# A change to a kernel

A Trainium2 kernel in Tile. Each change is traced through the code before it is run; then its result is given, and at the end why.

## The inputs

From the reference program:

~~~python
D_MODEL = 1024
BATCH = 1
SEQ = 256
DEPTH = 2
MIX_WIDTH = D_MODEL
N_HEADS = 8
QK_NOPE_DIM = 64
QK_ROPE_DIM = 32
V_HEAD_DIM = 64
Q_LORA_RANK = 384
KV_LORA_RANK = 256
ATTN_WIDTH = N_HEADS * V_HEAD_DIM
ROPE_THETA = 10000.0
Q_BLOCK = 128
CONV_WIDTH = MIX_WIDTH - ATTN_WIDTH
CONV_GROUPS = 8
CONV_K = 3
PROJ_SPLITS = (Q_LORA_RANK, KV_LORA_RANK, QK_ROPE_DIM, CONV_WIDTH, CONV_WIDTH, CONV_WIDTH)
PROJ_WIDTH = sum(PROJ_SPLITS)
D_FF = 2816
FFN_RESIDUAL = 0.5
N_MOD = 9
EPS = 1e-6
kernel_name = "hybrid_mla_shortconv_macaron_adaln"
_drawn_inputs = setup_inputs
def setup_inputs(seed: int = 0) -> dict:
    key = jax.random.key(seed)
    ks = iter(jax.random.split(key, 32))
    L, D = DEPTH, D_MODEL
    def nrm(shape, scale):
        return jax.random.normal(next(ks), shape, jnp.float32) * scale
    def gain(shape):
        return 1.0 + nrm(shape, 0.05)
    x = nrm((BATCH, SEQ, D), 1.0)
    c = nrm((BATCH, D), 1.0)
    offset = jax.random.randint(next(ks), (BATCH, 1), 0, 4096, dtype=jnp.int32)
    positions = offset + jnp.arange(SEQ, dtype=jnp.int32)[None, :]
    return {
        "x": x, "c": c, "positions": positions,
        "w_ada": nrm((L, D, N_MOD * D), 0.3 * D ** -0.5),
        "b_ada": nrm((L, N_MOD * D), 0.01),
        "ffn1_norm": gain((L, D)),
        "ffn1_w_gu": nrm((L, D, 2 * D_FF), D ** -0.5),
        "ffn1_w_down": nrm((L, D_FF, D), D_FF ** -0.5),
        "mix_norm": gain((L, D)),
        "w_in": nrm((L, D, PROJ_WIDTH), D ** -0.5),
        "q_a_norm": gain((L, Q_LORA_RANK)),
        "w_uq": nrm((L, Q_LORA_RANK, N_HEADS * (QK_NOPE_DIM + QK_ROPE_DIM)), Q_LORA_RANK ** -0.5),
        "kv_a_norm": gain((L, KV_LORA_RANK)),
        "w_ukv": nrm((L, KV_LORA_RANK, N_HEADS * (QK_NOPE_DIM + V_HEAD_DIM)), KV_LORA_RANK ** -0.5),
        "conv_w": nrm((L, CONV_K, CONV_WIDTH), CONV_K ** -0.5),
        "attn_out_norm": gain((L, ATTN_WIDTH)),
        "conv_out_norm": gain((L, CONV_WIDTH)),
        "w_o": nrm((L, MIX_WIDTH, D), MIX_WIDTH ** -0.5),
        "ffn2_norm": gain((L, D)),
        "ffn2_w_gu": nrm((L, D, 2 * D_FF), D ** -0.5),
        "ffn2_w_down": nrm((L, D_FF, D), D_FF ** -0.5),
        "final_norm": gain((D,)),
    }
def setup_inputs(seed=0):
    import zlib
    import numpy as np
    out = dict(_drawn_inputs(seed))
    spreads = {}
    factors = {'q_a_norm': 2.984, 'ffn2_norm': 2.702}
    for name, (base, spread) in spreads.items():
        noise = np.random.default_rng([zlib.crc32(name.encode()), seed]).standard_normal(out[name].shape)
        drawn = base * np.exp(spread * noise) if base else spread * noise
        out[name] = __import__('jax').numpy.asarray(drawn.astype(out[name].dtype))
    for name, factor in factors.items():
        out[name] = (out[name] * factor).astype(out[name].dtype)
    return out
~~~

## The kernel

This version passes the check below. Parts that the changes do not touch are left out, as marked.

~~~python
import math
from contextlib import ExitStack
from fractions import Fraction
import numpy as np
import concourse.bass as bass
import concourse.tile as tile
from concourse import mybir
from concourse._compat import with_exitstack
F32 = mybir.dt.float32
F32R = mybir.dt.float32r
I32 = mybir.dt.int32
AF = mybir.ActivationFunctionType
ALU = mybir.AluOpType
AX = mybir.AxisListType
P = 128
L = 2
D = 1024
S = 256
KD = D // P
FF = 2816
NJ = FF // P
H = 8
QR = 384
KVR = 256
AW = 512
CW = 512
# ... lines 27 to 32 stand in the diff
ADA_ORDER = [(0, m * 8 + i) for i in range(8) for m in (1, 0)]
for _l in range(L):
    for _g in ((2, 4), (3,), (5, 7), (6,)):
        ADA_ORDER += [(_l, m * 8 + i) for i in range(8) for m in _g]
    _n = _l + 1 < L
    ADA_ORDER += [(l, m * 8 + i) for i in range(8) for l, m in ((_l, 8), (_l + 1, 1))[:1 + _n]]
    ADA_ORDER += [(_l + 1, i) for i in range(8)] if _n else []
SM_L = NA + 8 * 3 + 3 + 2 + 12 + 4 + 4
C_MASK = 0
C_ID = 384
C_W = 512
O_FREQ = L * SM_L + 8
O_SGN = O_FREQ + 1
O_HPI = O_FREQ + 2
O_EPS = O_FREQ + 3
SM_W = O_FREQ + 4
# ... lines 49 to 76 left out
def _const_cols():
    r = np.arange(P)
    c = np.zeros((P, 4), np.float32)
    c[:, 0] = np.array(INV_FREQ, np.float32)[r // 8]
    c[:, 1] = -1.0
    c[:, 2] = np.float32(math.pi / 2)
    c[:, 3] = EPS
    return c
@with_exitstack
def trunk(ctx: ExitStack, tc, x_d, c_d, pos_d, small_d, cst_d, ada_d, gu1_d, dn1_d, win_d, up_d, wo_d, gu2_d, dn2_d, out_d):
    nc = tc.nc
    one = ctx.enter_context(tc.tile_pool(name="one", bufs=1))
    wp = ctx.enter_context(tc.tile_pool(name="wp", bufs=3))
# ... lines 90 to 96 stand in the diff
        return f"{s}_{uid[0]}"
    def f32(ap):
        return ap.bitcast(F32)
    def ps_tile():
        return psp.tile([P, 2, 512], F32, tag="ps", name=nm("ps"))
    def work(shape, tag, bufs=2, dt=F32):
        return wk.tile(shape, dt, tag=tag, name=nm(tag), bufs=bufs)
    x = one.tile([P, KD, S], F32, name="x")
    cb = one.tile([P, D], F32, name="cb")
    small = one.tile([P, SM_W], F32, name="small")
    cst = one.tile([P, C_W], F32, name="cst")
    uH = one.tile([P, KD, S + 2], F32R, name="uH")
    uL = one.tile([P, KD, S], F32R, name="uL")
    ones = one.tile([P, P], F32, name="ones")
    tq = one.tile([P, S], F32, name="tq")
    tk = one.tile([P, S], F32, name="tk")
    pi = one.tile([P, 32], I32, name="pi")
    c1 = one.tile([1, D], F32, tag="aH", name="c1")
    nc.sync.dma_start(c1, c_d)
    nc.sync.dma_start(small, small_d)
    nc.sync.dma_start(x[:, 0:4, :], x_d[:, 0:4, :])
    nc.gpsimd.dma_start(pi, pos_d)
    nc.gpsimd.memset(ones, 1.0)
    nc.gpsimd.memset(tq[0:64, :], 1.0)
    def sm(l, off, n=1):
        return small[:, l * SM_L + off:l * SM_L + off + n]
    O_N = {0: NA, 1: NA + 8, 2: NA + 16}
    O_QN, O_KVN, O_CW, O_AN, O_CN = NA + 24, NA + 27, NA + 29, NA + 41, NA + 45
    mods = [one.tile([P, NA], F32, name=f"mod{l}") for l in range(L)]
# ... lines 126 to 156 stand in the diff
        stream += [(gu1_d[l, j], CH, 2, WHOLE * P if l == 0 and j < 8 else 0) for j in range(NJ)]
        stream += [(dn1_d[l, j], CH, 2) for j in range(11)]
        up = [(up_d[l, :, a:a + n], n, 2) for a, n in ((0, CH), (CH, 1536), (CH + 1536, 768), (CH + 2304, 768))]
        wi = [(win_d[l, j], CH, 2) for j in range(9)]
        stream += wi[0:3] + up[0:2] + wi[3:4] + up[2:3] + wi[4:5] + up[3:4] + wi[5:9]
# ... lines 162 to 259 stand in the diff
        nc.scalar.activation(dH, src, AF.Copy, scale=scale)
    def lo_of(dL, dH, src, scale=None):
        if scale is None:
            nc.vector.tensor_tensor(dL, src, f32(dH), ALU.subtract)
        else:
            nc.vector.scalar_tensor_tensor(dL, src, scale, f32(dH), ALU.mult, ALU.subtract)
    class Pre:
        def __init__(self, l, sub):
            self.l, self.sub = l, sub
            self.gs = work([P, 8], "gs", 2)
            self.stat = Stat(D)
# ... lines 271 to 449 stand in the diff
        ckv, cq, conv, V, K = mf[:, 0:2], mf[:, 2:5], mf[:, 5:9], mf[:, 9:13], mf[:, 13:21]
        attn = mf[:, 0:4]
        ckvH, ckvL, cqH, cqL = mr[:, 0:2], mr[:, 2:4], mr[:, 4:7], mr[:, 7:10]
        atH, atL, cvH, cvL = mr[:, 0:4], mr[:, 10:14], mr[:, 14:18], mr[:, 18:22]
        Vv = V.rearrange("p a b -> p (a b)")
        ident = cst[:, C_ID:C_ID + P]
# ... lines 456 to 555 stand in the diff
            ps = ps_tile()
            for e in range(2):
# ... lines 558 to 602 stand in the diff
            for e in range(2):
# ... lines 604 to 716 stand in the diff
                if m % 4 == 0:
                    w = chunk()
                for k in range(4):
# ... lines 720 to 741 stand in the diff
            return one.tile([P, 32], F32, name=nm("ro"))
        ang = w("cc", 3)
        do(nc.vector.tensor_copy, ang, pi)
        do(ts, ang, ang, small[:, O_FREQ:O_FREQ + 1], None, ALU.mult)
        def rnd(dst, src, f):
            do(ts, dst, src, f, MAGIC, ALU.mult, ALU.add)
            do(ts, dst, dst, MAGIC, None, ALU.subtract)
        def fma(dst, a, f, b):
            do(stt, dst, a, f, b, ALU.mult, ALU.add)
        k, n, r, tot = w("cc", 3), w("cv", 2), w("cv", 2), w("cy", 2)
        pp = _parts(TWO_PI, (9, 20))
        inv2pi = float(np.float32(float(1 / TWO_PI)))
        for i, e in enumerate((20, 9)):
            rnd(n, ang, 2.0 ** -e)
            fma(ang, n, -(2.0 ** e), ang)
            c = _centred(2 ** e)
            cp = _parts(c, (9, 20))
            rnd(k, n, float(np.float32(float(c / TWO_PI))))
            dst = tot if i == 0 else r
            do(ts, dst, n, cp[0], None, ALU.mult)
            fma(dst, k, -pp[0], dst)
            for q in range(1, 3):
                fma(dst, n, cp[q], dst)
                fma(dst, k, -pp[q], dst)
        do(nc.vector.tensor_tensor, tot, tot, r, ALU.add)
        qq = _parts(TWO_PI, (12, 27))
        def red(v):
            rnd(k, v, inv2pi)
            for q in qq:
                fma(v, k, -q, v)
        red(ang)
        do(nc.vector.tensor_tensor, tot, tot, ang, ALU.add)
        red(tot)
        do(ts, tot, tot, 3.1415925, -3.1415925, ALU.min, ALU.max)
# ... lines 776 to 784 stand in the diff
            for q, t in enumerate((0, 0, 1, 2)):
# ... lines 786 to 809 stand in the diff
        nc.sync.dma_start(out_d[:, m, :], y)
def _tiles(w):
    k, m = w.shape[-2:]
    w = w.reshape(w.shape[:-2] + (k // P, P, m // P, P))
    return np.swapaxes(w, -3, -2)
def _layout(a):
    g = {}
    g["x"] = np.ascontiguousarray(a["x"][0].T.reshape(KD, P, S).transpose(1, 0, 2))
    g["c"] = np.ascontiguousarray(a["c"])
    g["pos"] = np.ascontiguousarray(np.broadcast_to(a["positions"][0].reshape(8, 32), (16, 8, 32)).reshape(P, 32))
    cols = []
    for l in range(L):
        for name in ("b_ada", "ffn1_norm", "mix_norm", "ffn2_norm", "q_a_norm", "kv_a_norm"):
            cols.append(a[name][l].reshape(-1, P).T)
        for j in range(3):
            cols.append(a["conv_w"][l, j].reshape(-1, P).T)
        for name in ("attn_out_norm", "conv_out_norm"):
            cols.append(a[name][l].reshape(-1, P).T)
    cols.append(a["final_norm"].reshape(-1, P).T)
    cols.append(_const_cols())
# ... lines 830 to 843 left out
    kv, kpe, q = w[:, :, QR:QR + KVR], w[:, :, QR + KVR:QR + KVR + 32], w[:, :, :QR]
    sw = np.concatenate([kpe[:, :, 16:], kpe[:, :, :16]], axis=2)
    parts = [kv, q, sw, sw, kpe, kpe]
# ... lines 847 to 865 left out
def kernel(**inputs):
# ... lines 867 to 871 left out
    for name in _INS:
        arrays[f"in_{name}"] = g[name]
        args.append(nc.dram_tensor(f"in_{name}", g[name].shape, mybir.dt.from_np(g[name].dtype), kind="ExternalInput").ap())
# ... lines 875 to 880 left out
~~~

## The check

Each version is built for the chip and then run in the instruction-level simulator with its race detector on. The run must end, and the outputs must be finite and agree with the reference within bounds. A version can fail by a data race, a semaphore race, a deadlock, NaN or inf, wrong values, a read of memory that it has not written, or a refusal by the build. The simulator fills memory that was never written with NaN and refuses most reads of bytes that still belong to an earlier tile. Tile gives a tile its slot at its first write; tiles of one tag take their slots in the order in which the code first writes them, while other ready work may be reordered; a deadlock over slots is found when the kernel is built.

## Change 1, to the kernel above

~~~diff
--- before.py
+++ after.py
@@ -27,6 +27,8 @@
 EPS = 1e-6
 CH = 16 * P
 WHOLE = 4
+LOAD_LEAD, SPLIT_LEAD, ADA_LEAD, URGENT = 12000, 3000, 3000, 2000
+GU_SLACK, DN_SLACK, CV_SLACK = 3000, 4000, 3000
 NA = 72
 SCALE = 96.0 ** -0.5
 NEG = -1.0e30
@@ -90,7 +92,6 @@
     wk = ctx.enter_context(tc.tile_pool(name="wk", bufs=2))
     drp = ctx.enter_context(tc.tile_pool(name="drp", bufs=1, space=bass.MemoryType.DRAM))
     psp = ctx.enter_context(tc.tile_pool(name="psp", bufs=4, space=bass.MemoryType.PSUM))
-    ctx.enter_context(tc.manual_schedule())
     uid = [0]
     def nm(s):
         uid[0] += 1
@@ -126,31 +127,33 @@
     ada_at = {k: i for i, k in enumerate(ADA_ORDER)}
     ada_pos = [0]
     ada_tiles = []
-    def ada_load(upto):
-        while len(ada_tiles) < min(upto, len(ADA_ORDER) // 2):
-            c = len(ada_tiles)
-            a = wk.tile([P, 2, D], F32, tag="ada", name=nm("ada"), bufs=2)
-            if c:
-                nc.sync.dma_start(a.rearrange("p a b -> p (a b)"), ada_d[c])
-            else:
-                nc.sync.dma_start(a[:, 0, :], ada_d[c, :, 0:D])
-                nc.sync.dma_start(x[:, 4:8, :], x_d[:, 4:8, :])
-                nc.sync.dma_start(a[:, 1, :], ada_d[c, :, D:])
-            ada_tiles.append(a)
-    def ada(n):
-        for _ in range(n):
+    def ada(upto):
+        while ada_pos[0] < upto:
             i = ada_pos[0]
-            if i >= len(ADA_ORDER):
-                break
             ada_pos[0] += 1
             l, t = ADA_ORDER[i]
-            ada_load(i // 2 + 1)
+            if i % 2 == 0:
+                a = wk.tile([P, 2, D], F32, tag="ada", name=nm("ada"), bufs=2)
+                ada_tiles.append(a)
+                p = tc.cur_priority
+                tc.cur_priority = p - LOAD_LEAD
+                if i:
+                    nc.sync.dma_start(a.rearrange("p a b -> p (a b)"), ada_d[i // 2])
+                else:
+                    nc.sync.dma_start(a[:, 0, :], ada_d[0, :, 0:D])
+                    nc.sync.dma_start(x[:, 4:8, :], x_d[:, 4:8, :])
+                    nc.sync.dma_start(a[:, 1, :], ada_d[0, :, D:])
+                tc.cur_priority = p
             a = ada_tiles[i // 2][:, i % 2, :]
             nc.vector.tensor_tensor_reduce(out=a, in0=a, in1=cb, scale=1.0, scalar=sm(l, t),
                                            op0=ALU.mult, op1=ALU.add, accum_out=mods[l][:, t:t + 1])
-        ada_load(ada_pos[0] // 2 + 1)
     def mod(l, m, i, n=1):
-        assert all(ada_at[l, m * 8 + q] < ada_pos[0] for q in range(i, i + n)), (l, m, i, ada_pos[0])
+        need = max(ada_at[l, m * 8 + q] for q in range(i, i + n)) + 1
+        if need > ada_pos[0]:
+            p = tc.cur_priority
+            tc.cur_priority = p - ADA_LEAD
+            ada(need)
+            tc.cur_priority = p
         return mods[l][:, m * 8 + i:m * 8 + i + n]
     stream = []
     for l in range(L):
@@ -162,98 +165,69 @@
         stream += [(wo_d[l, j], CH, 2) for j in range(4)]
         stream += [(gu2_d[l, j], CH, 2) for j in range(NJ)]
         stream += [(dn2_d[l, j], CH, 2) for j in range(11)]
-    raws = []
-    parts = []
-    done = set()
     taken = [0]
-    def fetch(upto):
-        while len(raws) < min(upto, len(stream)):
-            raw = wp.tile([P, CH], F32, tag="raw", name=nm("raw"), bufs=3)
-            nc.sync.dma_start(raw[:, :stream[len(raws)][1]], stream[len(raws)][0])
-            raws.append(raw)
-    def split_next(limit):
-        i = len(parts)
-        if i >= min(limit, len(stream)) or (i >= 3 and i - 3 not in done):
-            return None
-        fetch(i + 1)
-        n, cuts = stream[i][1], stream[i][2]
+    def chunk():
+        i = taken[0]
+        taken[0] += 1
+        src, n, cuts = stream[i][:3]
         z0 = stream[i][3] if len(stream[i]) > 3 else 0
+        raw = wp.tile([P, CH], F32, tag="raw", name=nm("raw"), bufs=3)
         hi = wp.tile([P, CH], F32R, tag="hi", name=nm("hi"), bufs=3)
         lo = wp.tile([P, CH], F32R, tag="lo", name=nm("lo"), bufs=3)
-        raw = raws[i]
-        parts.append((hi, lo))
+        due(-LOAD_LEAD)
+        nc.sync.dma_start(raw[:, :n], src)
         c = (n - z0) // cuts
-        zs = [slice(z0 + q * c, z0 + (q + 1) * c) for q in range(cuts)]
-        def sub(z):
+        for q in range(cuts):
+            z = slice(z0 + q * c, z0 + (q + 1) * c)
+            due(c / 128 * 322 * q - SPLIT_LEAD)
+            nc.scalar.activation(hi[:, z], raw[:, z], AF.Copy)
             nc.vector.tensor_tensor(lo[:, z], raw[:, z], f32(hi[:, z]), ALU.subtract)
-        def hi_():
-            for z in zs:
-                nc.scalar.activation(hi[:, z], raw[:, z], AF.Copy)
-        return [hi_] + [lambda z=z: sub(z) for z in zs]
-    def chunk(ahead=True):
-        i = taken[0]
-        taken[0] += 1
-        assert len(parts) > i
-        if ahead:
-            fetch(min(i + 4, len(parts) + 3))
-        return parts[i]
-    def finish():
-        done.add(taken[0] - 1)
-    jobs = []
-    def run(fs):
-        for f in fs or []:
-            f()
-    def job(*stages):
-        jobs.append(list(stages))
-    def step(*more):
-        live = jobs + [list(m) for m in more if m]
-        jobs.clear()
-        while live:
-            for j in live:
-                j.pop(0)()
-            live = [j for j in live if j]
+        return raw, hi, lo
+    clock = [20000.0]
+    def due(t):
+        tc.cur_priority = int(clock[0] + t)
+    def mm(dst, a, b, **kw):
+        due(0)
+        nc.tensor.matmul(dst, a, b, **kw)
+        clock[0] += math.prod(b.shape[1:]) * (1.67 if b.dtype == F32 else 0.42)
     def mm3(dst, w, t, aH, aL, first, last, ext=0):
-        hi, lo = w
+        hi, lo = w[-2:]
         n = S + ext
         wh = hi[:, t * P:(t + 1) * P]
         wl = lo[:, t * P:(t + 1) * P]
-        nc.tensor.matmul(dst[:, :n], wh, aH[:, :n], start=first, stop=False, skip_group_check=True)
-        nc.tensor.matmul(dst[:, :S], wh, aL, start=False, stop=False, skip_group_check=True)
-        nc.tensor.matmul(dst[:, :n], wl, aH[:, :n], start=False, stop=last, skip_group_check=True)
+        mm(dst[:, :n], wh, aH[:, :n], start=first, stop=False, skip_group_check=True)
+        mm(dst[:, :S], wh, aL, start=False, stop=False, skip_group_check=True)
+        mm(dst[:, :n], wl, aH[:, :n], start=False, stop=last, skip_group_check=True)
     class Stat:
         def __init__(self, n):
             self.acc = None
             self.n = n
-            self.sq = []
-        def square(self, src):
+        def add(self, src):
             t = work([P, S], "sq" if self.acc else "acc", 3)
             nc.scalar.activation(t, src, AF.Square)
             if self.acc is None:
                 self.acc = t
             else:
-                self.sq.append(t)
-        def add(self):
-            for t in self.sq:
                 nc.vector.tensor_tensor(self.acc, self.acc, t, ALU.add)
-            self.sq = []
         def sums(self, ps, first, last):
-            nc.tensor.matmul(ps, ones, self.acc, start=first, stop=last)
-        def rstd(self, r, ps=None):
+            mm(ps, ones, self.acc, start=first, stop=last)
+        def rstd(self, r, ps=None, then=None):
             more = ps is not None
             if not more:
                 ps = ps_tile()[:, 0, :S]
             self.sums(ps, not more, True)
+            due(-URGENT)
             y = work([P, S], "rs_y", 1)
             me = work([P, S], "rs_me", 1)
             a = work([P, S], "rs_a", 1)
-            def guess():
-                nc.scalar.activation(y, ps, AF.Abs_reciprocal_sqrt, scale=1.0 / self.n, bias=small[:, O_EPS:O_EPS + 1])
-                nc.scalar.activation(me, ps, AF.Identity, scale=1.0 / self.n, bias=small[:, O_EPS:O_EPS + 1])
-            def newton():
-                nc.vector.scalar_tensor_tensor(a, y, -0.5, y, ALU.mult, ALU.mult)
-                nc.vector.tensor_tensor(a, a, me, ALU.mult)
-                nc.vector.scalar_tensor_tensor(r, a, 1.5, y, ALU.add, ALU.mult)
-            return [guess, newton]
+            eps = small[:, O_EPS:O_EPS + 1]
+            nc.scalar.activation(y, ps, AF.Abs_reciprocal_sqrt, scale=1.0 / self.n, bias=eps)
+            nc.scalar.activation(me, ps, AF.Identity, scale=1.0 / self.n, bias=eps)
+            if then is not None:
+                warm(y[:, 0:1], then)
+            nc.vector.scalar_tensor_tensor(a, y, -0.5, y, ALU.mult, ALU.mult)
+            nc.vector.tensor_tensor(a, a, me, ALU.mult)
+            nc.vector.scalar_tensor_tensor(r, a, 1.5, y, ALU.add, ALU.mult)
     def warm(src, func):
         nc.scalar.activation(work([P, 1], "warm", 2), src, func)
     def hi_of(dH, src, scale=1.0):
@@ -271,179 +245,123 @@
         def shift(self, k, n=1):
             return mod(self.l, 3 * self.sub, k, n)
         def scale(self, k):
-            nc.vector.scalar_tensor_tensor(self.gs[:, k:k + 1], mod(self.l, 3 * self.sub + 1, k), 1.0,
+            g = self.gs[:, k:k + 1]
+            nc.vector.scalar_tensor_tensor(g, mod(self.l, 3 * self.sub + 1, k), 1.0,
                                            sm(self.l, O_N[self.sub] + k), ALU.add, ALU.mult)
+            return g
         def shifts(self):
             hcol = uH[:, :, S:S + 1].squeeze(2)
             lcol = uH[:, :, S + 1:S + 2].squeeze(2)
-            nc.scalar.activation(hcol, self.shift(0, KD), AF.Copy)
-            nc.vector.tensor_tensor(lcol, self.shift(0, KD), f32(hcol), ALU.subtract)
-        def stages(self, ks):
-            def hi():
-                for k in ks:
-                    self.scale(k)
-                    hi_of(uH[:, k, :S], x[:, k, :], self.gs[:, k:k + 1])
-                for k in ks:
-                    self.stat.square(x[:, k, :])
-            def lo():
-                for k in ks:
-                    lo_of(uL[:, k, :], uH[:, k, :S], x[:, k, :], self.gs[:, k:k + 1])
-                self.stat.add()
-                if KD - 3 in ks:
-                    self.shifts()
-            return [hi, lo]
+            sh = self.shift(0, KD)
+            nc.scalar.activation(hcol, sh, AF.Copy)
+            nc.vector.tensor_tensor(lcol, sh, f32(hcol), ALU.subtract)
+        def put(self, k):
+            g = self.scale(k)
+            hi_of(uH[:, k, :S], x[:, k, :], g)
+            lo_of(uL[:, k, :], uH[:, k, :S], x[:, k, :], g)
+            self.stat.add(x[:, k, :])
     def residual(src, m, l, sub, f):
         g = work([P, 1], "gate", 4)
         nc.vector.tensor_scalar(g, mod(l, 3 * sub + 2, m), 1.0, f, ALU.add, ALU.mult)
         nc.vector.scalar_tensor_tensor(x[:, m, :], src, g, x[:, m, :], ALU.mult, ALU.add)
-    def ffn(l, sub, pre, nxt, n_gu, n_dn, first=False):
-        step()
-        def start(j, pg, pu, r):
+    def ffn(l, sub, pre, nxt, first=False):
+        def evac(j, pg, pu, r):
             sg = work([P, S], "cc", 3)
             if first:
                 nc.scalar.activation(sg, pg, AF.Silu)
-                return lambda: nc.vector.tensor_tensor(sg, pu, sg, ALU.mult), sg
-            b = work([P, 2], "gb", 2)
-            nc.vector.tensor_reduce(b, pg[:, :, S:S + 2], AX.X, ALU.add)
-            g2 = work([P, 2, S], "g2", 2)
-            nc.vector.tensor_tensor(g2, pg[:, :, :S], r.unsqueeze(1).to_broadcast([P, 2, S]), ALU.mult)
-            nc.scalar.activation(sg, g2[:, 0, :], AF.Silu, bias=b[:, 0:1])
-            return (lambda: nc.vector.scalar_tensor_tensor(sg, g2[:, 1, :], b[:, 1:2], sg, ALU.add, ALU.mult)), sg
-        def evac(e, n_ada, sp):
-            sp = sp or [lambda: None] * 3
-            sp[0]()
-            if e is None:
-                ada(n_ada)
-                run(sp[1:])
-                return
-            mul, sg = start(*e)
-            ada(n_ada)
-            sp[1]()
-            mul()
-            hi_of(aH[:, e[0], :], sg)
-            sp[2]()
-            lo_of(aL[:, e[0], :], aH[:, e[0], :], sg)
+                nc.vector.tensor_tensor(sg, pu, sg, ALU.mult)
+            else:
+                b = work([P, 2], "gb", 2)
+                nc.vector.tensor_reduce(b, pg[:, :, S:S + 2], AX.X, ALU.add)
+                g2 = work([P, 2, S], "g2", 2)
+                nc.vector.tensor_tensor(g2, pg[:, :, :S], r.unsqueeze(1).to_broadcast([P, 2, S]), ALU.mult)
+                nc.scalar.activation(sg, g2[:, 0, :], AF.Silu, bias=b[:, 0:1])
+                nc.vector.scalar_tensor_tensor(sg, g2[:, 1, :], b[:, 1:2], sg, ALU.add, ALU.mult)
+            hi_of(aH[:, j, :], sg)
+            lo_of(aL[:, j, :], aH[:, j, :], sg)
+            if j == NJ - 1:
+                warm(sg[:, 0:1], AF.Abs_reciprocal_sqrt)
         j0 = 0
-        todo = []
         if first:
             warm(ones[:, 0:1], AF.Silu)
-            ada_load(1)
-            fetch(1)
-            ada_load(2)
-            fetch(2)
             cp = ps_tile()
             for q in range(2):
                 nc.tensor.matmul(cp[:, q, :], ones[0:1, :], c1[:, q * 512:(q + 1) * 512], start=True, stop=True)
-            ro = rope()
+            for e in range(2):
+                nc.scalar.activation(cb[:, e * 512:(e + 1) * 512], cp[:, e, :], AF.Silu)
             r = work([P, S], "r", 1)
             st = ps_tile()
             for q in range(2):
                 a = one.tile([P, 4, S], F32, tag="aL", name=nm("sq"))
                 nc.scalar.activation(a, x[:, 4 * q:4 * q + 4, :], AF.Square)
-                if q == 0:
-                    for e in range(2):
-                        nc.scalar.activation(cb[:, e * 512:(e + 1) * 512], cp[:, e, :], AF.Silu)
-                    run(ro[:6])
-                    ro = ro[6:]
-                else:
-                    warm(ones[:, 0:1], AF.Abs_reciprocal_sqrt)
                 nc.vector.tensor_tensor(a[:, 0:2], a[:, 0:2], a[:, 2:4], ALU.add)
                 pre.stat.acc = work([P, S], "acc", 3)
                 nc.vector.tensor_tensor(pre.stat.acc, a[:, 0], a[:, 1], ALU.add)
                 if q == 0:
-                    ada(1)
-                    pre.stat.sums(st[:, 0, :S], True, False)
-            guess, newton = pre.stat.rstd(r, st[:, 0, :S])
-            ada(1)
-            guess()
-            newton()
+                    nc.tensor.matmul(st[:, 0, :S], ones, pre.stat.acc, start=True, stop=False)
+            warm(pre.stat.acc[:, 0:1], AF.Abs_reciprocal_sqrt)
+            pre.stat.rstd(r, st[:, 0, :S], AF.Silu)
             pts = [ps_tile() for _ in range(4)]
             for k in range(KD):
+                due(-URGENT)
+                gs, sh = pre.scale(k), pre.shift(k)
+                due(-URGENT)
                 xr = work([P, S], "nt", 2)
                 nc.vector.tensor_tensor(xr, x[:, k, :], r, ALU.mult)
-                if k:
-                    ada(2)
-                ada_load(k + 3)
-                fetch(k + 3)
-                pre.scale(k)
-                gs, sh = pre.gs[:, k:k + 1], pre.shift(k)
                 hf = work([P, S], "cc", 3)
                 nc.scalar.activation(hf, xr, AF.Identity, scale=gs, bias=sh)
                 nc.scalar.activation(uH[:, k, :S], xr, AF.Identity, scale=gs, bias=sh)
-                if k == 0:
-                    warm(ones[:, 0:1], AF.Silu)
-                sp = split_next(k + 1)
-                sp[0]()
                 lo_of(uL[:, k, :], uH[:, k, :S], hf)
-                sp[1]()
-                sp[2]()
-                raw = raws[k]
-                w = chunk(False)
+                w = chunk()
                 for j in range(8):
                     for h in range(2):
                         dst = pts[j // 2][:, h, (j % 2) * S:(j % 2 + 1) * S]
                         st, t = k == 0 and j % 2 == 0, 2 * j + h
                         if t < WHOLE:
-                            nc.tensor.matmul(dst, raw[:, t * P:(t + 1) * P], hf, start=st, stop=k == KD - 1,
-                                             skip_group_check=True)
+                            mm(dst, w[0][:, t * P:(t + 1) * P], hf, start=st, stop=k == KD - 1, skip_group_check=True)
                         else:
                             mm3(dst, w, t, uH[:, k, :], uL[:, k, :], st, k == KD - 1)
-                finish()
+            due(20000)
+            rope()
             nc.sync.dma_start(cst, cst_d)
-            for j in range(8):
-                z = slice((j % 2) * S, (j % 2 + 1) * S)
-                todo.append((j, pts[j // 2][:, 0, z], pts[j // 2][:, 1, z], None))
             j0 = 8
         aH = one.tile([P, NJ, S], F32R, tag="aH", name=nm("aH"))
         aL = one.tile([P, NJ, S], F32R, tag="aL", name=nm("aL"))
-        if first:
-            evac(todo.pop(0), 0, None)
-            evac(todo.pop(0), 0, split_next(taken[0] + 1))
-            run(split_next(taken[0] + 2))
+        for j in range(j0):
+            z = slice((j % 2) * S, (j % 2 + 1) * S)
+            due(GU_SLACK + 1000 * j)
+            evac(j, pts[j // 2][:, 0, z], pts[j // 2][:, 1, z], None)
         r = None
-        ada0 = ada_pos[0]
         for j in range(j0, NJ):
             w = chunk()
             pt = ps_tile()
             for k in range(KD):
                 for h in range(2):
                     mm3(pt[:, h, :], w, 2 * k + h, uH[:, k, :], uL[:, k, :], k == 0, k == KD - 1, 0 if first else 2)
-            n = ada0 + n_gu * (j - j0 + 1) // (NJ - j0) - ada_pos[0]
-            sp = split_next(taken[0] + 2)
-            evac(todo.pop(0) if todo else None, n, sp)
-            if len(todo) > 0:
-                evac(todo.pop(0), 0, None)
-            if first:
-                run(ro[:4])
-                ro = ro[4:]
-            finish()
             if r is None and not first:
                 r = work([P, S], "r", 1)
-                run(pre.stat.rstd(r))
-            todo.append((j, pt[:, 0, :S], pt[:, 1, :S], None) if first else (j, pt, None, r))
-        ada0 = ada_pos[0]
+                pre.stat.rstd(r, then=AF.Silu)
+            due(GU_SLACK)
+            if first:
+                evac(j, pt[:, 0, :S], pt[:, 1, :S], None)
+            else:
+                evac(j, pt, None, r)
         for t in range(KD * NJ):
             m, k = divmod(t, NJ)
             if t % 16 == 0:
                 w = chunk()
-                n = max(0, ada0 + n_dn * min(t // 16 + 1, 9) // 9 - ada_pos[0])
-                sp = split_next(taken[0] + 2) or [lambda: None] * 3
-                if t == 0:
-                    evac(todo.pop(0), n, sp)
-                    warm(small[:, O_EPS:O_EPS + 1], AF.Abs_reciprocal_sqrt)
-                else:
-                    step([sp[0], sp[1]], [lambda: ada(n)])
-            elif t % 16 == 8:
-                step([sp[2]] if t > 16 else None)
             if k == 0:
                 ps = ps_tile()[:, 0, :S]
             mm3(ps, w, t % 16, aH[:, k, :], aL[:, k, :], k == 0, k == NJ - 1)
-            if t % 16 == 15:
-                finish()
             if k == NJ - 1:
-                tail = nxt.stages([m]) if nxt is not None else [lambda m=m: fin.square(x[:, m, :]), fin.add]
-                job(lambda ps=ps, m=m: residual(ps, m, l, sub, 0.5), *tail)
-        step()
+                due(DN_SLACK if m < KD - 1 else -URGENT)
+                residual(ps, m, l, sub, 0.5)
+                if nxt is None:
+                    fin.add(x[:, m, :])
+                else:
+                    nxt.put(m)
+                    if m == 5:
+                        nxt.shifts()
     def mixer(l, pre, nxt):
         mf = one.tile([P, NJ, S], F32, tag="aH", name=nm("mf"))
         mr = one.tile([P, NJ, S], F32R, tag="aL", name=nm("mr"))
@@ -456,100 +374,87 @@
         mask = cst[:, C_MASK:C_MASK + 384]
         skv, sq_, scv, sat = Stat(KVR), Stat(QR), Stat(CW), Stat(AW)
         r = work([P, S], "r", 1)
-        def ahead():
-            return split_next(taken[0] + 2)
         def proj(pt, w, i):
             for k in range(KD):
                 mm3(pt[:, i, :], w, i * KD + k, uH[:, k, :], uL[:, k, :], k == 0, k == KD - 1, 2)
         def scaled(pt):
             b = work([P, 2], "pb", 4)
             g2 = work([P, 2, S], "g2", 2)
-            def f():
-                nc.vector.tensor_reduce(b, pt[:, :, S:S + 2], AX.X, ALU.add)
-                nc.vector.tensor_tensor(g2, pt[:, :, :S], r.unsqueeze(1).to_broadcast([P, 2, S]), ALU.mult)
-            return f, [(g2[:, i, :], b[:, i:i + 1]) for i in range(2)]
+            nc.vector.tensor_reduce(b, pt[:, :, S:S + 2], AX.X, ALU.add)
+            nc.vector.tensor_tensor(g2, pt[:, :, :S], r.unsqueeze(1).to_broadcast([P, 2, S]), ALU.mult)
+            return [(g2[:, i, :], b[:, i:i + 1]) for i in range(2)]
         def plain(dst, gb):
             nc.scalar.activation(dst, gb[0], AF.Identity, bias=gb[1])
         def normed(src, i, off, r_, dH, dL):
             n = work([P, S], "nt", 2)
-            return [lambda: nc.vector.scalar_tensor_tensor(n, src[:, i, :], sm(l, off + i), r_, ALU.mult, ALU.mult),
-                    lambda: hi_of(dH[:, i, :], n), lambda: lo_of(dL[:, i, :], dH[:, i, :], n)]
-        def both(a, b):
-            return [lambda f=f, g=g: (f(), g()) for f, g in zip(a, b)]
+            nc.vector.scalar_tensor_tensor(n, src[:, i, :], sm(l, off + i), r_, ALU.mult, ALU.mult)
+            hi_of(dH[:, i, :], n)
+            lo_of(dL[:, i, :], dH[:, i, :], n)
+        def q_latent(i, gb):
+            plain(cq[:, i, :], gb)
+            hi_of(cqH[:, i, :], cq[:, i, :], sm(l, O_QN + i))
+            lo_of(cqL[:, i, :], cqH[:, i, :], cq[:, i, :], sm(l, O_QN + i))
+            sq_.add(cq[:, i, :])
         w = chunk()
         pt = ps_tile()
         proj(pt, w, 0)
-        r_job = pre.stat.rstd(r)
+        pre.stat.rstd(r)
         proj(pt, w, 1)
-        finish()
-        step(ahead())
-        f, gb = scaled(pt)
-        def ckv_act(gb=gb):
-            for i in range(2):
-                plain(ckv[:, i, :], gb[i])
-            for i in range(2):
-                skv.square(ckv[:, i, :])
-        job(*r_job, f, ckv_act, skv.add)
+        due(-URGENT)
+        gb = scaled(pt)
+        for i in range(2):
+            plain(ckv[:, i, :], gb[i])
+            skv.add(ckv[:, i, :])
         w = chunk()
         pt = ps_tile()
         proj(pt, w, 0)
-        step(ahead())
         proj(pt, w, 1)
-        finish()
         rkv = work([P, S], "rh", 2)
-        kv_job = skv.rstd(rkv)
-        f, gb = scaled(pt)
-        def cq_act(i, gb):
-            plain(cq[:, i, :], gb)
-            sq_.square(cq[:, i, :])
-            hi_of(cqH[:, i, :], cq[:, i, :], sm(l, O_QN + i))
-        def cq_lo(i):
-            lo_of(cqL[:, i, :], cqH[:, i, :], cq[:, i, :], sm(l, O_QN + i))
-            sq_.add()
-        job(*kv_job, *both(normed(ckv, 0, O_KVN, rkv, ckvH, ckvL), normed(ckv, 1, O_KVN, rkv, ckvH, ckvL)))
-        job(f, lambda gb=gb: (cq_act(0, gb[0]), cq_act(1, gb[1])), lambda: (cq_lo(0), cq_lo(1)))
+        skv.rstd(rkv)
+        for i in range(2):
+            normed(ckv, i, O_KVN, rkv, ckvH, ckvL)
+        due(0)
+        gb = scaled(pt)
+        for i in range(2):
+            q_latent(i, gb[i])
         w = chunk()
         pt = ps_tile()
         proj(pt, w, 0)
-        step(ahead())
         proj(pt, w, 1)
-        finish()
-        f, gb = scaled(pt)
         kp = work([P, S], "cc", 3)
         kt = work([P, S], "cy", 2)
-        def kpe():
-            nc.vector.tensor_tensor(kt[64:128, :], kp[0:64, :], tk[0:64, :], ALU.mult)
-            nc.vector.tensor_tensor(kp[64:128, :], kp[64:128, :], tk[64:128, :], ALU.mult)
-            nc.vector.tensor_tensor(kt[64:128, :], kt[64:128, :], kp[64:128, :], ALU.add)
-        job(f, lambda gb=gb: (cq_act(2, gb[0]), plain(kp, gb[1])), lambda: cq_lo(2), kpe,
-            lambda: nc.scalar.activation(K[64:128, :, :], kt[64:128, :].unsqueeze(1).to_broadcast([64, H, S]), AF.Copy))
-        wu = chunk()
+        due(-URGENT)
+        gb = scaled(pt)
+        q_latent(2, gb[0])
+        plain(kp, gb[1])
+        nc.vector.tensor_tensor(kt[64:128, :], kp[0:64, :], tk[0:64, :], ALU.mult)
+        nc.vector.tensor_tensor(kp[64:128, :], kp[64:128, :], tk[64:128, :], ALU.mult)
+        nc.vector.tensor_tensor(kt[64:128, :], kt[64:128, :], kp[64:128, :], ALU.add)
+        nc.scalar.activation(K[64:128, :, :], kt[64:128, :].unsqueeze(1).to_broadcast([64, H, S]), AF.Copy)
+        wu = chunk()[1:]
         pn = ps_tile()
         for i in range(4):
             dst = pn[:, i // 2, (i % 2) * S:(i % 2 + 1) * S]
             for k in range(2):
                 mm3(dst, wu, 2 * i + k, ckvH[:, k, :], ckvL[:, k, :], k == 0, k == 1)
-        step(ahead())
+        due(-URGENT)
+        for e in range(2):
+            nc.scalar.activation(K[0:64, e::2, :], pn[64 * e:64 * e + 64].rearrange("p a (b s) -> p (a b) s", s=S),
+                                 AF.Copy)
         rq = work([P, S], "rh", 2)
         tqr = work([P, S], "tqr", 1)
-        q_job = sq_.rstd(rq)
-        job(*q_job, lambda: nc.vector.tensor_tensor(tqr, tq, rq, ALU.mult), lambda: warm(rq[:, 0:1], AF.Exp))
-        def k_evac():
-            for e in range(2):
-                nc.scalar.activation(K[0:64, e::2, :], pn[64 * e:64 * e + 64].rearrange("p a (b s) -> p (a b) s", s=S),
-                                     AF.Copy)
-        job(k_evac)
+        sq_.rstd(rq, then=AF.Exp)
+        nc.vector.tensor_tensor(tqr, tq, rq, ALU.mult)
         pv = ps_tile()
         for tb in range(2):
             z = slice(tb * P, (tb + 1) * P)
             for k in range(2):
                 vs = slice(1024 + k * 512, 1024 + (k + 1) * 512)
-                nc.tensor.matmul(pv[:, tb, :], ckvH[:, k, z], wu[0][:, vs], start=(k == 0), stop=False)
-                nc.tensor.matmul(pv[:, tb, :], ckvH[:, k, z], wu[1][:, vs], start=False, stop=False)
-                nc.tensor.matmul(pv[:, tb, :], ckvL[:, k, z], wu[0][:, vs], start=False, stop=(k == 1))
-        finish()
-        step()
-        job(lambda: nc.scalar.activation(Vv, pv.rearrange("p a b -> p (a b)"), AF.Copy))
+                mm(pv[:, tb, :], ckvH[:, k, z], wu[0][:, vs], start=(k == 0), stop=False)
+                mm(pv[:, tb, :], ckvH[:, k, z], wu[1][:, vs], start=False, stop=False)
+                mm(pv[:, tb, :], ckvL[:, k, z], wu[0][:, vs], start=False, stop=(k == 1))
+        due(0)
+        nc.scalar.activation(Vv, pv.rearrange("p a b -> p (a b)"), AF.Copy)
         hd = [dict() for _ in range(4)]
         SL = (slice(0, 128), slice(128, 384))
         def q_part(p, w, o):
@@ -558,45 +463,44 @@
                 for k in range(3):
                     mm3(ps[:, e, :], w, o + e * 3 + k, cqH[:, k, :], cqL[:, k, :], k == 0, k == 2)
             q = hd[p]["q"] = work([P, 2, S], "qh", 2)
-            return lambda: nc.vector.tensor_tensor(q, ps[:, :, :S], tqr.unsqueeze(1).to_broadcast([P, 2, S]), ALU.mult)
+            due(-URGENT)
+            nc.vector.tensor_tensor(q, ps[:, :, :S], tqr.unsqueeze(1).to_broadcast([P, 2, S]), ALU.mult)
         def s_part(p):
             d = hd[p]
             ps = d["ps"] = ps_tile()
             for e in range(2):
                 q = d["q"][:, e, :]
-                nc.tensor.matmul(ps[:, e, SL[0]], q[:, 0:128], K[:, 2 * p + e, 0:128], start=True, stop=True)
-                nc.tensor.matmul(ps[:, e, SL[1]], q[:, 128:256], K[:, 2 * p + e, :], start=True, stop=True,
-                                 skip_group_check=True)
+                mm(ps[:, e, SL[0]], q[:, 0:128], K[:, 2 * p + e, 0:128], start=True, stop=True)
+                mm(ps[:, e, SL[1]], q[:, 128:256], K[:, 2 * p + e, :], start=True, stop=True, skip_group_check=True)
             ex = d["e"] = work([P, 2, 384], "e", 2)
             mx = work([P, 4], "mx", 2)
             ls = work([P, 4], "ls", 2)
             eb = [(e, b, 2 * e + b) for e in range(2) for b in range(2)]
-            def top():
-                for e, b, i in eb:
-                    nc.vector.tensor_tensor_reduce(out=ex[:, e, SL[b]], in0=ps[:, e, SL[b]], in1=mask[:, SL[b]],
-                                                   scale=SCALE, scalar=-3.0e38, op0=ALU.add, op1=ALU.max,
-                                                   accum_out=mx[:, i:i + 1])
-                nc.vector.tensor_scalar(mx, mx, -1.0, None, ALU.mult)
-            def exps():
-                for e, b, i in eb:
-                    nc.scalar.activation(ex[:, e, SL[b]], ex[:, e, SL[b]], AF.Exp, bias=mx[:, i:i + 1],
-                                         accum_out=ls[:, i:i + 1])
-                if p == 3:
-                    warm(ls[:, 0:1], AF.Abs_reciprocal_sqrt)
-            def norm():
-                nc.vector.reciprocal(ls, ls)
-                for e, b, i in eb:
-                    nc.vector.tensor_scalar(ex[:, e, SL[b]], ex[:, e, SL[b]], ls[:, i:i + 1], None, ALU.mult)
-            return [top, exps, norm]
+            due(-URGENT)
+            for e, b, i in eb:
+                nc.vector.tensor_tensor_reduce(out=ex[:, e, SL[b]], in0=ps[:, e, SL[b]], in1=mask[:, SL[b]],
+                                               scale=SCALE, scalar=-3.0e38, op0=ALU.add, op1=ALU.max,
+                                               accum_out=mx[:, i:i + 1])
+            nc.vector.tensor_scalar(mx, mx, -1.0, None, ALU.mult)
+            for e, b, i in eb:
+                nc.scalar.activation(ex[:, e, SL[b]], ex[:, e, SL[b]], AF.Exp, bias=mx[:, i:i + 1],
+                                     accum_out=ls[:, i:i + 1])
+            if p == 3:
+                warm(ls[:, 0:1], AF.Abs_reciprocal_sqrt)
+            nc.vector.reciprocal(ls, ls)
+            for e, b, i in eb:
+                nc.vector.tensor_scalar(ex[:, e, SL[b]], ex[:, e, SL[b]], ls[:, i:i + 1], None, ALU.mult)
         def t_part(p):
             d = hd[p]
             ps = d["ps"]
             for e in range(2):
                 for b in range(3):
                     z = slice(b * P, (b + 1) * P)
+                    due(0)
                     nc.tensor.transpose(ps[:, e, z], d["e"][:, e, z], ident)
             pT = d["pT"] = work([P, 2, 384], "pT", 1)
-            return lambda: nc.scalar.activation(pT, ps[:, :, 0:384], AF.Copy)
+            due(-URGENT)
+            nc.scalar.activation(pT, ps[:, :, 0:384], AF.Copy)
         def av_part(p):
             d = hd[p]
             ps = d["ps"]
@@ -604,113 +508,65 @@
                 h = 2 * p + e
                 av = ps[64 * e:64 * e + 64, 0, :]
                 pT = d["pT"][:, e, :]
-                nc.tensor.matmul(av[:, 0:256], Vv[:, h * 64:(h + 1) * 64], pT[:, 0:256], start=True, stop=False,
-                                 skip_group_check=True)
-                nc.tensor.matmul(av[:, 128:256], Vv[:, 512 + h * 64:512 + (h + 1) * 64], pT[:, 256:384], start=False,
-                                 stop=True, skip_group_check=True)
-            def out():
-                nc.scalar.activation(attn[:, p, :], ps[:, 0, :S], AF.Copy)
-                sat.square(attn[:, p, :])
-            return [out, sat.add]
+                mm(av[:, 0:256], Vv[:, h * 64:(h + 1) * 64], pT[:, 0:256], start=True, stop=False, skip_group_check=True)
+                mm(av[:, 128:256], Vv[:, 512 + h * 64:512 + (h + 1) * 64], pT[:, 256:384], start=False, stop=True,
+                   skip_group_check=True)
+            due(0)
+            nc.scalar.activation(attn[:, p, :], ps[:, 0, :S], AF.Copy)
+            sat.add(attn[:, p, :])
         part = {}
-        def conv_job(n, gb):
+        def conv_step(n, gb):
             i, s = divmod(n, 3)
             if s == 0:
-                c_ = part[i] = work([P, S], "cc", 3)
-                return [lambda: plain(c_, gb)]
-            if s == 1:
-                c_ = part[i]
+                part[i] = work([P, S], "cc", 3)
+                plain(part[i], gb)
+            elif s == 1:
                 cp = work([P, S + 2], "cpad", 2)
-                y = part[i] = work([P, S], "cy", 2)
+                y = work([P, S], "cy", 2)
                 wc = [sm(l, O_CW + 4 * q + i) for q in range(3)]
                 nc.gpsimd.memset(cp[:, 0:2], 0.0)
-                def fir():
-                    nc.vector.scalar_tensor_tensor(y, cp[:, 1:S + 1], wc[1], y, ALU.mult, ALU.add)
-                    nc.vector.scalar_tensor_tensor(y, cp[:, 2:S + 2], wc[2], y, ALU.mult, ALU.add)
-                return [lambda: None,
-                        lambda: nc.vector.scalar_tensor_tensor(cp[:, 2:], gb[0], gb[1], c_, ALU.add, ALU.mult),
-                        lambda: nc.scalar.activation(y, cp[:, 0:S], AF.Copy, scale=wc[0]), fir]
-            y = part[i]
-            return [lambda: nc.vector.scalar_tensor_tensor(conv[:, i, :], gb[0], gb[1], y, ALU.add, ALU.mult),
-                    lambda: scv.square(conv[:, i, :]), scv.add]
+                nc.vector.scalar_tensor_tensor(cp[:, 2:], gb[0], gb[1], part[i], ALU.add, ALU.mult)
+                nc.scalar.activation(y, cp[:, 0:S], AF.Copy, scale=wc[0])
+                nc.vector.scalar_tensor_tensor(y, cp[:, 1:S + 1], wc[1], y, ALU.mult, ALU.add)
+                nc.vector.scalar_tensor_tensor(y, cp[:, 2:S + 2], wc[2], y, ALU.mult, ALU.add)
+                part[i] = y
+            else:
+                nc.vector.scalar_tensor_tensor(conv[:, i, :], gb[0], gb[1], part[i], ALU.add, ALU.mult)
+                scv.add(conv[:, i, :])
         cn = [0]
-        def conv_done(pt):
-            f, gb = scaled(pt)
-            a = conv_job(cn[0], gb[0])
-            b = conv_job(cn[0] + 1, gb[1])
-            if cn[0] % 3 == 1:
-                b = [lambda: None] * 4 + b
-            cn[0] += 2
-            merged = []
-            for q in range(max(len(a), len(b))):
-                merged += [[x_[q] for x_ in (a, b) if q < len(x_)]]
-            job(f, *[lambda fs=fs: run(fs) for fs in merged])
-        def ada2():
-            return [lambda: ada(1), lambda: ada(1)] if l == 0 else None
         def conv2(mid=None):
             w = chunk()
             pt = ps_tile()
             proj(pt, w, 0)
-            step(ahead(), ada2())
             if mid is not None:
                 mid()
             proj(pt, w, 1)
-            finish()
-            conv_done(pt)
-        def q_unit(p, w, o):
-            f = q_part(p, w, o)
-            step()
-            job(f)
+            due(CV_SLACK)
+            for gb in scaled(pt):
+                conv_step(cn[0], gb)
+                cn[0] += 1
+        def head_norm(stat, src, off, dH, dL):
+            r_ = work([P, S], "rh", 2)
+            stat.rstd(r_)
+            for i in range(4):
+                normed(src, i, off, r_, dH, dL)
         wq = chunk()
-        q_unit(0, wq, 0)
-        q_unit(1, wq, 6)
-        finish()
-        step(ahead())
-        s0 = s_part(0)
-        job(*s0)
+        q_part(0, wq, 0)
+        q_part(1, wq, 6)
+        s_part(0)
         conv2()
         for p in range(4):
-            f = t_part(p)
-            step()
-            job(f)
+            t_part(p)
             if p == 3:
                 break
-            s1 = s_part(p + 1)
-            step()
-            job(*s1)
-            o = av_part(p)
-            step()
-            job(*o)
+            s_part(p + 1)
+            av_part(p)
             if p < 2:
                 w = chunk()
-                q_unit(p + 2, w, 0)
-                finish()
-                step(ahead())
+                q_part(p + 2, w, 0)
             conv2()
-        def last_av():
-            o = av_part(3)
-            step()
-            job(*o)
-        conv2(last_av)
-        rat = work([P, S], "rh", 2)
-        rcv = work([P, S], "rh", 2)
-        def head_norm(r_, src, off, dH, dL):
-            st = [normed(src, i, off, r_, dH, dL) for i in range(2)]
-            out = both(*st)
-            st = [normed(src, i, off, r_, dH, dL) for i in range(2, 4)]
-            return out + both(*st)
-        def at_mm():
-            a_job = sat.rstd(rat)
-            job(*a_job, *head_norm(rat, attn, O_AN, atH, atL))
-        w = chunk()
-        pt = ps_tile()
-        step(ahead(), ada2())
-        proj(pt, w, 0)
-        at_mm()
-        step()
-        proj(pt, w, 1)
-        finish()
-        conv_done(pt)
+        conv2(lambda: av_part(3))
+        conv2(lambda: head_norm(sat, attn, O_AN, atH, atL))
         acc = [ps_tile(), ps_tile()]
         for half, (zH, zL) in enumerate(((atH, atL), (cvH, cvL))):
             for m in range(KD):
@@ -720,22 +576,18 @@
                     dst = acc[m // 4][:, (m % 4) // 2, (m % 2) * S:(m % 2 + 1) * S]
                     mm3(dst, w, (m % 4) * 4 + k, zH[:, k, :], zL[:, k, :],
                         half == 0 and k == 0 and m % 2 == 0, half == 1 and k == 3)
-                if m % 4 == 3:
-                    finish()
-                step(ahead())
                 if half == 0 and m == 3:
-                    c_job = scv.rstd(rcv)
-                    job(*c_job, *head_norm(rcv, conv, O_CN, cvH, cvL))
+                    head_norm(scv, conv, O_CN, cvH, cvL)
                 if half == 1 and m % 2 == 1:
-                    def res(m=m, a=acc[m // 4][:, (m % 4) // 2, :]):
-                        residual(a[:, 0:S], m - 1, l, 1, 1.0)
-                        residual(a[:, S:2 * S], m, l, 1, 1.0)
-                    job(res, *nxt.stages([m - 1, m]))
-        step()
+                    due(-URGENT)
+                    for q in (m - 1, m):
+                        residual(acc[m // 4][:, (m % 4) // 2, (q % 2) * S:(q % 2 + 1) * S], q, l, 1, 1.0)
+                        nxt.put(q)
+                    if m == 5:
+                        nxt.shifts()
     def rope():
-        ops = []
         def do(f, *a):
-            ops.append(lambda: f(*a))
+            f(*a)
         ts = nc.vector.tensor_scalar
         stt = nc.vector.scalar_tensor_tensor
         def w(tag, bufs):
@@ -776,9 +628,9 @@
         do(stt, ang, tot, -1.0, tot, ALU.mult, ALU.max)
         tr = one.tile([P, 3, 32], F32, name="tr")
         sc = drp.tile([3, P, 32], F32, name="sc")
-        ops.append(lambda: nc.scalar.activation(tr[:, 0, :], ang, AF.Sin, bias=small[:, O_HPI:O_HPI + 1], scale=-1.0))
-        ops.append(lambda: nc.scalar.activation(tr[:, 1, :], tot, AF.Sin, scale=small[:, O_SGN:O_SGN + 1]))
-        ops.append(lambda: nc.scalar.activation(tr[:, 2, :], tot, AF.Sin))
+        nc.scalar.activation(tr[:, 0, :], ang, AF.Sin, bias=small[:, O_HPI:O_HPI + 1], scale=-1.0)
+        nc.scalar.activation(tr[:, 1, :], tot, AF.Sin, scale=small[:, O_SGN:O_SGN + 1])
+        nc.scalar.activation(tr[:, 2, :], tot, AF.Sin)
         def spread():
             nc.gpsimd.dma_start(sc.rearrange("c p i -> p c i"), tr)
             v = sc.rearrange("c (f b) i -> c f (b i)", b=8)
@@ -786,24 +638,17 @@
                 nc.gpsimd.dma_start(tq[64 + 16 * q:80 + 16 * q, :], v[t])
             for q, t in enumerate((1, 2, 1, 2, 0, 0, 0, 0)):
                 nc.gpsimd.dma_start(tk[16 * q:16 * q + 16, :], v[t])
-        ops.append(spread)
-        return ops
+        spread()
     fin = Stat(D)
     pre = Pre(0, 0)
     for l in range(L):
         p1, p2 = Pre(l, 1), Pre(l, 2)
-        if l == 0:
-            ffn(l, 0, pre, p1, 24, 12, first=True)
-        else:
-            ffn(l, 0, pre, p1, 22, 14)
+        ffn(l, 0, pre, p1, first=l == 0)
         mixer(l, p1, p2)
         pre = Pre(l + 1, 0) if l + 1 < L else None
-        if l == 0:
-            ffn(l, 2, p2, pre, 24, 12)
-        else:
-            ffn(l, 2, p2, pre, 8, 0)
+        ffn(l, 2, p2, pre)
     r = work([P, S], "r", 1)
-    run(fin.rstd(r))
+    fin.rstd(r)
     for m in range(KD):
         y = work([P, S], "cc", 3)
         nc.vector.scalar_tensor_tensor(y, x[:, m, :], small[:, L * SM_L + m:L * SM_L + m + 1], r, ALU.mult, ALU.mult)
~~~

### Trace

1. Hunks in order.
- Constants: scheduling leads and slacks.
- `tc.manual_schedule()` is removed; Tile orders by priority.
- `ada_load` is folded into `ada(upto)`, which `mod` calls on demand. It touches tag `ada` (2 slots), `mods`, `cb`, and the load of `x[:, 4:8, :]`.
- `fetch`/`split_next` are merged into `chunk()`: tags `raw`, `hi`, `lo`, 3 slots each; returns three tiles. `mm`, `due` are added. `Stat.add` and `rstd` emit at once: tags `acc`, `sq`, `rs_*`, `warm`.
- `Pre.put`, `ffn`: the first-layer prologue loses `ada_load`, `fetch` and the `ada(1)` calls; `rope()` moves behind the k loop; evacuation is inline. PSUM tag `ps` (4 slots of 2 banks), `cc`, `aH`, `aL`, `uH`, `uL`.
- `mixer` projections: jobs become inline code; `rh`, `g2`, `pb`, `nt`, `cc`, `cy`.
- Attention parts: inline; `qh`, `e`, `mx`, `ls`, `pT`.
- `conv_step`, `conv2`, `head_norm`: inline; `cpad`, `cy`.
- Output projection: `head_norm(scv, ...)`, residuals, `put`, `shifts`.
- `rope`: emits directly; `tr`, `sc`, `tq`, `tk`.
- Main loop: the new `ffn` signature.
The kernel holds no hand-written semaphores. Tile derives the waits between conflicting accesses from the order in which they are traced.

2. Who writes `x` before its first read? The preamble has `nc.sync.dma_start(x[:, 0:4, :], x_d[:, 0:4, :])`. The only load of the other half is `nc.sync.dma_start(x[:, 4:8, :], x_d[:, 4:8, :])`. Before the change it was traced by `ada_load(1)`, the second line of the `first` block. After the change it sits in `ada` under `i % 2 == 0` with `i == 0`, and `ada` is called only from `mod`.

3. Where is the first `mod` call? The callers are `shift`, `scale` and `residual`. `Pre.__init__` makes `gs` and a `Stat` and calls none of them. The `first` block traces in this order:
- `warm`, two matmuls into `cp`, two Silu into `cb`.
- q = 0: Square of `x[:, 0:4, :]`, two adds, the matmul into `st` with `start=True`.
- q = 1: `nc.scalar.activation(a, x[:, 4 * q:4 * q + 4, :], AF.Square)`, which reads `x[:, 4:8, :]`.
- `warm`, `pre.stat.rstd(r, st[:, 0, :S], AF.Silu)`.
- k = 0: `pre.scale(0)` calls `mod(0, 1, 0)`. `ada_at[0, 8] = 0`, so need = 1 > 0, and `ada(1)` traces the load.
The old `ada(1)` inside q == 0 is removed too.

4. Does the priority rescue it? The load is traced at `p - LOAD_LEAD`, below a priority already cut by `ADA_LEAD`. Priority only ranks ready work. In trace order the Square is a read with no earlier writer, and the load is a later write to the same bytes, so the edge runs from read to write. The Square at q = 1 therefore reads 4 × 256 × 4 = 4096 bytes per partition on 128 partitions that nothing has written. `x` is a tile of its own in pool `one`, with its slot given at the first half's load. Any NaN fill would pass through `pre.stat.acc`, `st` and `r` into every `xr`. This holds on every schedule.

5. `ada` itself. `ADA_ORDER` has 144 entries, so 72 tiles. At k = 0 scale needs 1 and shift needs 2; at k = 7 they need 15 and 16. A tile stays half-read only until the next entry, and tile i//2 + 1 is created after both halves of tile i//2 are traced, so 2 slots suffice. `cb` is written before the k loop. In `ffn(0, 2)`, `residual` asks for (0, 64 + m) and `put` for (1, 8 + m), and `shifts` pulls (1, 0..7). `mod` traces each write before it returns the view.

6. `chunk`. For the first 8 chunks z0 = 512 and c = (2048 − 512)/2 = 768, so `hi`/`lo` cover 512:2048. Tiles t < 4 read `w[0]`, the fp32 `raw`, against fp32 `hf`. Tiles t ≥ 4 start at column 512. `mm3` takes `w[-2:]`, which is (hi, lo) both for the triple and for `wu = chunk()[1:]`. Every use of chunk i is traced before chunk i + 1 is made, so the 3 slots form no cycle. The mixer takes wi0–2, up0, up1, wi3, up2, wi4, up3, wi5, wi6, wi7, wi8, which matches `stream`. Six `conv2` calls give 12 steps, 4 channels × 3.

7. PSUM slots, `first` block. `cp` and `st` take two slots. `pts[0..3]` need all four, and the readers of `cp` (Silu) and `st` (`rstd`) are traced earlier and need no further `ps` tile. The tile for j = 8 waits for `pts[0]`, freed by `evac(0)` and `evac(1)`. These write `aH`, whose slot `c1` frees after the `cp` matmuls, and `aL`, freed by the q = 1 adds. No reader waits on a later tile.

8. Shared banks. In `pts` and `acc` only the even column group carries `start`. The Trainium skill, "PSUM — Partial Sum Buffer", states that the later group then finds its bits clear and overwrites, provided the start matmul is issued first. `mm` gives rising priorities in code order. At k = 0, j = 1 uses the same `w[0]` and `hf` as j = 0, and j = 0 ranks first. For `acc`, m and m + 1 share a chunk but have different column ranges. Any risk there lies later than step 4.

9. PSUM slots, mixer. The longest holds are s(p) and s(p + 1) together until `av_part(p)`. The others are s3 with `pt` in `conv2(lambda: av_part(3))`, and two `acc` tiles with the `rstd` tile of `scv`. The most is three of four.

10. Work tags. `qh`: q0, q1, then q2 after `s_part(0)`. `pT` (1 slot): t(p), av(p), t(p + 1). `rh`: `rkv` is consumed before the `r_` of `head_norm(sat, ...)` is written, and `rq` before that of `head_norm(scv, ...)`. `acc` (3 slots): `scv` and `sat` live together and both are summed before `nxt.put`. `gs`: three tiles are made early but written one per sub-layer. All of these release in code order.

11. Aliases and moved reads. `attn[:, 0]` overlays `ckv[:, 0]`, last read in `normed`. `attn[:, 2]` overlays `cq[:, 0]`, last read in `q_latent`. `atH` overlays `ckvH`/`ckvL`, last read by the `pv` matmuls. `shifts` at m == 5 writes columns 256 and 257 of `uH` after the last `ext=2` reader is traced and before the next one. `rope()` and the `cst` load are traced in the first `ffn`, ahead of the mixer's reads of `tq`, `tk`, `mask` and `ident`. The new `warm` calls are ScalarE reads of SBUF tiles written just before (`y`, `sg`, `pre.stat.acc`). The bodies of `ada_d`'s layout and the builder call are left out and are not needed.

12. Weighing. Steps 5 to 11 show no slot cycle and no illegal operand, so the build is expected to succeed. The certain fault is step 4, met in the first prologue: the Square at q = 1 reads `x[:, 4:8, :]` before its load, which is now traced only at the first `mod` call. The possible bank-order issue of step 8 comes later. The forecast is a read of never-written memory. If that read is let through, NaN in `r` and in the output follows.

Verdict before the run: it reads memory that it has not written, or goes out of bounds (chance of passing: 3 in 100).

### Result

The version read memory that it had not written, or went out of bounds.

~~~text
RuntimeError: Attempt to read data for sbuf tensor x_69 (id: 6) accessed memory that's uninitialized
~~~

## Trying a fix

Step 4 found this fault. The message's `x_69` is, going by its name, the tile `x`, and the uninitialized bytes fit the half `x[:, 4:8, :]`. The suffix 69 and id 6 are labels that no printed line sets. A repair must trace that half's load before the q = 1 Square.

~~~diff
--- before.py
+++ after.py
@@ -117,4 +117,5 @@
     nc.sync.dma_start(small, small_d)
     nc.sync.dma_start(x[:, 0:4, :], x_d[:, 0:4, :])
+    nc.sync.dma_start(x[:, 4:8, :], x_d[:, 4:8, :])
     nc.gpsimd.dma_start(pi, pos_d)
     nc.gpsimd.memset(ones, 1.0)
@@ -142,5 +143,4 @@
                 else:
                     nc.sync.dma_start(a[:, 0, :], ada_d[0, :, 0:D])
-                    nc.sync.dma_start(x[:, 4:8, :], x_d[:, 4:8, :])
                     nc.sync.dma_start(a[:, 1, :], ada_d[0, :, D:])
                 tc.cur_priority = p
~~~

Both halves of `x` now have a traced writer in the preamble, so Tile makes each Square wait for its load. The load is moved, not doubled, so no tile or slot is added. The remaining risk is what the early stop hid. The build already got through the whole kernel, which makes a slot cycle unlikely; a pass is more likely than not. Chance of passing: 75 in 100.

The patched version passed the check.

The run bears out step 4: with the upper half's load traced in the preamble, the same check passes, though the patched version was not run on a chip. The patch cures the fault. It gives up that load's `LOAD_LEAD` priority and its place between the two halves of the first `ada` tile. An `ada(1)` placed after the two Silu writes to `cb` and ahead of the q loop would also trace the load in time; that was not run.

## Why change 1 failed

Tile draws dependencies from the order in which the code traces accesses, so a read traced before its write does not wait for it, and a lower `tc.cur_priority` on the load adds no wait. Before the change, `ada_load(1)` at the top of the `first` block traced the load first.

A chip would be harmed too (not run): by the code, stale bytes would enter `pre.stat.acc` and then `r`.

The trace in hindsight. Steps 2 to 4 decided it: they placed the first `mod` call after the q = 1 Square.

Step 9 counts one slot too many. A tile takes its slot at its first write, and `acc[1]` is first written at m = 4, after the `rstd` tile of `scv` and its two readers are traced at m = 3. In code order the holds in the mixer therefore reach two slots, and its conclusion that four suffice is unaffected.

The first result settles that the build succeeds and that the read is refused instead of spreading NaN. The patched version keeps the `mm` ordering doubted in step 8, which passed in the simulator only. Step 4's read-to-write edge rested on Tile's tracking rule, not on a printed line.

To carry over. When a prefetch helper becomes an on-demand call, list every load it carried, including loads of unrelated tensors, and check that each is still traced before the first read of those bytes. A priority setting does not create that order.
